# Reordering the hand-over from LayerNorm 1 to the FFN: row-wise transposes, gains, hi/lo splits and first gate/up products

A Trainium2 kernel in raw Bass, reviewed for correctness before it was run.

## The reference

~~~python
import math
import jax, jax.numpy as jnp
from jax import lax
import numpy as np
D_MODEL = 2048
BATCH = 1
SEQ = 256
DEPTH = 1
GRID_W = 64
NA_HEADS = 8
NA_HEAD_DIM = 128
NA_WIDTH = NA_HEADS * NA_HEAD_DIM
NA_MAX_ROWS = 8
NA_COLS = 16
S5_GROUP = 16
S5_GROUPS = 64
S5_WIDTH = S5_GROUP * S5_GROUPS
S5_STATE = 64
D_FF = 256 * (-(-8 * D_MODEL // (3 * 256)))
IN_COLS = 3 * NA_WIDTH + S5_WIDTH + 2 * D_MODEL
LN_EPS = 1e-5
DEEPNORM_ALPHA = (2.0 * DEPTH) ** 0.25
DEEPNORM_BETA = (8.0 * DEPTH) ** -0.25
kernel_name = "hybrid_natten_s5_gated_deepnorm"
def _layer_norm(x, g, b):
    xf = x.astype(jnp.float32)
    mu = jnp.mean(xf, axis=-1, keepdims=True)
    var = jnp.mean(jnp.square(xf - mu), axis=-1, keepdims=True)
    y = (xf - mu) * lax.rsqrt(var + LN_EPS) * g.astype(jnp.float32) + b.astype(jnp.float32)
    return y.astype(x.dtype)
def _neighbourhood_attention(q, k, v, rpb):
    bsz, seq = q.shape[0], q.shape[1]
    rows = seq // GRID_W
    kh = min(NA_MAX_ROWS, rows)
    kw = NA_COLS
    grid = lambda t: t.reshape(bsz, rows, GRID_W, NA_HEADS, NA_HEAD_DIM)
    qg, kg, vg = grid(q), grid(k), grid(v)
    cols = jnp.arange(GRID_W)
    col_start = jnp.clip(cols - kw // 2, 0, GRID_W - kw)
    col_mask = (cols[None, :] >= col_start[:, None]) & (cols[None, :] < col_start[:, None] + kw)
    col_idx = jnp.clip(cols[None, :] - cols[:, None], -(kw - 1), kw - 1) + (NA_COLS - 1)
    rpb32 = rpb.astype(jnp.float32)
    scale = NA_HEAD_DIM ** -0.5
    def row_block(r):
        r0 = jnp.clip(r - kh // 2, 0, rows - kh)
        q_r = lax.dynamic_index_in_dim(qg, r, axis=1, keepdims=False)
        k_b = lax.dynamic_slice_in_dim(kg, r0, kh, axis=1)
        v_b = lax.dynamic_slice_in_dim(vg, r0, kh, axis=1)
        s = jnp.einsum("bqhd,bikhd->bhqik", q_r, k_b).astype(jnp.float32) * scale
        row_idx = r0 + jnp.arange(kh) - r + (NA_MAX_ROWS - 1)
        bias = rpb32[:, row_idx][:, :, col_idx].transpose(0, 2, 1, 3)
        s = jnp.where(col_mask[None, None, :, None, :], s + bias[None], -1e30)
        p = jax.nn.softmax(s.reshape(bsz, NA_HEADS, GRID_W, kh * GRID_W), axis=-1)
        p = p.reshape(s.shape).astype(v.dtype)
        return jnp.einsum("bhqik,bikhd->bqhd", p, v_b)
    out = lax.map(row_block, jnp.arange(rows))
    return out.transpose(1, 0, 2, 3, 4).reshape(bsz, seq, NA_WIDTH)
def _s5_scan(u, a_re, a_im, log_dt, b_re, b_im, c_re, c_im, reverse):
    f32 = jnp.float32
    lam = lax.complex(a_re.astype(f32), a_im.astype(f32))
    dt = jnp.exp(log_dt.astype(f32))[:, None]
    lam_bar = jnp.exp(lam * dt)
    b = lax.complex(b_re.astype(f32), b_im.astype(f32))
    b_bar = ((lam_bar - 1.0) / lam)[..., None] * b
    bu = jnp.einsum("blgc,gpc->blgp", u.astype(jnp.complex64), b_bar)
    a = jnp.broadcast_to(lam_bar, bu.shape)
    def combine(e1, e2):
        a1, s1 = e1
        a2, s2 = e2
        return a1 * a2, a2 * s1 + s2
    _, states = lax.associative_scan(combine, (a, bu), reverse=reverse, axis=1)
    return (jnp.einsum("blgp,gcp->blgc", states.real, c_re.astype(f32))
            - jnp.einsum("blgp,gcp->blgc", states.imag, c_im.astype(f32)))
def setup_inputs(seed: int = 0) -> dict:
    key = jax.random.key(seed)
    ks = jax.random.split(key, 32)
    f32 = jnp.float32
    L = DEPTH
    nrm = lambda k, shape, sc: jax.random.normal(k, shape, f32) * sc
    n = jnp.arange(S5_STATE, dtype=f32)
    return {
        "x": nrm(ks[0], (BATCH, SEQ, D_MODEL), 1.0),
        "w_in": nrm(ks[1], (L, D_MODEL, IN_COLS), D_MODEL ** -0.5),
        "b_gate": nrm(ks[2], (L, 2 * D_MODEL), 0.02),
        "na_rpb": nrm(ks[3], (L, NA_HEADS, 2 * NA_MAX_ROWS - 1, 2 * NA_COLS - 1), 0.1),
        "w_na_out": nrm(ks[4], (L, NA_WIDTH, D_MODEL), NA_WIDTH ** -0.5),
        "s5_a_re": -0.5 + nrm(ks[5], (L, 2, S5_GROUPS, S5_STATE), 0.01),
        "s5_a_im": math.pi * n + nrm(ks[6], (L, 2, S5_GROUPS, S5_STATE), 0.01),
        "s5_log_dt": jax.random.uniform(ks[7], (L, 2, S5_GROUPS), f32, math.log(1e-3), math.log(1e-1)),
        "s5_b_re": nrm(ks[8], (L, 2, S5_GROUPS, S5_STATE, S5_GROUP), (2 * S5_GROUP) ** -0.5),
        "s5_b_im": nrm(ks[9], (L, 2, S5_GROUPS, S5_STATE, S5_GROUP), (2 * S5_GROUP) ** -0.5),
        "s5_c_re": nrm(ks[10], (L, 2, S5_GROUPS, S5_GROUP, S5_STATE), (2 * S5_STATE) ** -0.5),
        "s5_c_im": nrm(ks[11], (L, 2, S5_GROUPS, S5_GROUP, S5_STATE), (2 * S5_STATE) ** -0.5),
        "s5_d": nrm(ks[12], (L, S5_GROUPS, S5_GROUP), 1.0),
        "w_glu": nrm(ks[13], (L, S5_WIDTH, S5_WIDTH), S5_WIDTH ** -0.5),
        "b_glu": nrm(ks[14], (L, S5_WIDTH), 0.02),
        "w_s5_out": nrm(ks[15], (L, S5_WIDTH, D_MODEL), S5_WIDTH ** -0.5),
        "w_out": nrm(ks[16], (L, D_MODEL, D_MODEL), DEEPNORM_BETA * D_MODEL ** -0.5),
        "ln1_g": 1.0 + nrm(ks[17], (L, D_MODEL), 0.02),
        "ln1_b": nrm(ks[18], (L, D_MODEL), 0.02),
        "w_ffn_gate": nrm(ks[19], (L, D_MODEL, D_FF), D_MODEL ** -0.5),
        "w_ffn_up": nrm(ks[20], (L, D_MODEL, D_FF), D_MODEL ** -0.5),
        "w_ffn_down": nrm(ks[21], (L, D_FF, D_MODEL), DEEPNORM_BETA * D_FF ** -0.5),
        "ln2_g": 1.0 + nrm(ks[22], (L, D_MODEL), 0.02),
        "ln2_b": nrm(ks[23], (L, D_MODEL), 0.02),
    }
def reference(x, w_in, b_gate, na_rpb, w_na_out, s5_a_re, s5_a_im, s5_log_dt, s5_b_re, s5_b_im,
              s5_c_re, s5_c_im, s5_d, w_glu, b_glu, w_s5_out, w_out, ln1_g, ln1_b,
              w_ffn_gate, w_ffn_up, w_ffn_down, ln2_g, ln2_b):
    bsz, seq, _ = x.shape
    splits = [NA_WIDTH, 2 * NA_WIDTH, 3 * NA_WIDTH, 3 * NA_WIDTH + S5_WIDTH,
              3 * NA_WIDTH + S5_WIDTH + D_MODEL]
    for l in range(DEPTH):
        proj = x @ w_in[l]
        q, k, v, u, g_att, g_ssm = jnp.split(proj, splits, axis=-1)
        g_att = jax.nn.sigmoid(g_att + b_gate[l, :D_MODEL])
        g_ssm = jax.nn.sigmoid(g_ssm + b_gate[l, D_MODEL:])
        heads = lambda t: t.reshape(bsz, seq, NA_HEADS, NA_HEAD_DIM)
        y_att = _neighbourhood_attention(heads(q), heads(k), heads(v), na_rpb[l]) @ w_na_out[l]
        ug = u.astype(jnp.float32).reshape(bsz, seq, S5_GROUPS, S5_GROUP)
        y_f = _s5_scan(ug, s5_a_re[l, 0], s5_a_im[l, 0], s5_log_dt[l, 0], s5_b_re[l, 0], s5_b_im[l, 0],
                       s5_c_re[l, 0], s5_c_im[l, 0], reverse=False)
        y_b = _s5_scan(ug, s5_a_re[l, 1], s5_a_im[l, 1], s5_log_dt[l, 1], s5_b_re[l, 1], s5_b_im[l, 1],
                       s5_c_re[l, 1], s5_c_im[l, 1], reverse=True)
        y_s = (y_f + y_b + s5_d[l].astype(jnp.float32) * ug).reshape(bsz, seq, S5_WIDTH).astype(x.dtype)
        y_s = jax.nn.gelu(y_s)
        y_s = y_s * jax.nn.sigmoid(y_s @ w_glu[l] + b_glu[l])
        y_ssm = y_s @ w_s5_out[l]
        mix = (g_att * y_att + g_ssm * y_ssm) @ w_out[l]
        h = _layer_norm(DEEPNORM_ALPHA * x + mix, ln1_g[l], ln1_b[l])
        ff = (jax.nn.silu(h @ w_ffn_gate[l]) * (h @ w_ffn_up[l])) @ w_ffn_down[l]
        x = _layer_norm(DEEPNORM_ALPHA * h + ff, ln2_g[l], ln2_b[l])
    return x
_drawn_inputs = setup_inputs
def setup_inputs(seed=0):
    import zlib
    import numpy as np
    out = dict(_drawn_inputs(seed))
    spreads = {}
    factors = {'b_gate': 52.792,
     'na_rpb': 8.0,
     's5_a_re': 64.0,
     's5_a_im': 60.592,
     's5_log_dt': 62.0,
     's5_b_re': 64.0,
     's5_b_im': 64.0,
     's5_c_re': 64.0,
     's5_c_im': 64.0,
     'b_glu': 56.612,
     'ln1_g': 2.712,
     'ln1_b': 2.726,
     'ln2_g': 8.015,
     'ln2_b': 8.153}
    for name, (base, spread) in spreads.items():
        noise = np.random.default_rng([zlib.crc32(name.encode()), seed]).standard_normal(out[name].shape)
        drawn = base * np.exp(spread * noise) if base else spread * noise
        out[name] = __import__('jax').numpy.asarray(drawn.astype(out[name].dtype))
    for name, factor in factors.items():
        out[name] = (out[name] * factor).astype(out[name].dtype)
    return out
~~~

## The kernel before

This version passed the check below.

Parts that the change does not touch are left out, as marked.

~~~python
from contextlib import ExitStack
import numpy as np
import concourse.bass as bass
from concourse import mybir
F32 = mybir.dt.float32
F32R = mybir.dt.float32r
I32 = mybir.dt.int32
ALU = mybir.AluOpType
ACT = mybir.ActivationFunctionType
AX = mybir.AxisListType
P = 128
T = 256
TT = T // P
D = 2048
KD = D // P
HEADS = 8
DH = 128
GRID_W = 64
ROWS = T // GRID_W
NA_ROWS = 8
WIN = 16
NW = HEADS * DH
SW = 1024
KS = SW // P
GROUPS = 64
GC = 16
NS = 64
DFF = 5632
KF = DFF // P
EPS = 1e-5
ALPHA = 2.0 ** 0.25
SCALE = DH ** -0.5
X_TO_W = {0: 0, 3: 1, 5: 2, 7: 3}
LAG_P = 3
LAG = 2
XP = 8
HC = 1024
RING = 6
HIS = 4
SPL = 3
PER_F = 12
TILES = 8
Q = 4
NB = T // Q
AT, BT = 4, 8
BASE = 2 * AT + 2 * BT
O_AC, O_AS, O_BC, O_BS = 0, AT, 2 * AT, 2 * AT + BT
BAND, SHIFT = 160, 96
TOK = np.arange(T).reshape(ROWS, GRID_W).T.reshape(-1)
H_U = 0
H_V = H_U + 2 * KS
H_LOOP = H_V + 2 * KS
H_NA1 = H_LOOP + PER_F * HEADS
H_GLU = H_NA1 + 8
H_NA2 = H_GLU + 8
H_S5O = H_NA2 + 8
H_WO = H_S5O + KD
H_FF = H_WO + 4 * (KD // 2)
H_DN = H_FF + 4 * KF
H_END = H_DN + 4 * (KF // 2)
N_U, N_V, N_LOOP = 0, 8, 12
N_NA1 = N_LOOP + 6 * HEADS
N_GLU, N_NA2, N_S5O = N_NA1 + 8, N_NA1 + 16, N_NA1 + 24
N_WO = N_S5O + KD
N_FF = N_WO + 8
N_DN = N_FF + 2 * KF
U_ORDER = [(0, 0), (1, 0), (2, 0), (0, 1), (1, 1), (2, 1)] + [(n, h) for n in range(3, KS) for h in range(2)]
FF_ORDER = [(0, 0), (1, 0), (2, 0), (3, 0), (0, 1), (1, 1), (2, 1), (3, 1), (4, 0), (4, 1), (5, 0), (5, 1)]
LN2_DVE, LN2_POOL = [0, 1, 2, 4, 5, 6], [3, 7]
LN2_BANKS = (0, 1, 2, 3, 6, 7)
U_EVAC = [i + LAG for i, (_, h) in enumerate(U_ORDER) if h == 1]
EXP_C = [1 / 2, 1 / 6, 1 / 24, 1 / 120, 1 / 720, 1 / 5040]
SIN_C = [-1 / 6, 1 / 120, -1 / 5040, 1 / 362880, -1 / 39916800, 1 / 6227020800]
COS_C = [-1 / 2, 1 / 24, -1 / 720, 1 / 40320, -1 / 3628800, 1 / 479001600]
MAGIC = 12582912.0
LN2_HI, LN2_LO = 0.693359375, -2.12194440e-4
TWO_PI = [6.28125, 0.0019340515136718750, 1.2556659146753e-06]
ROWS_N = tuple((d, j, j + 1 if d else Q - j) for d in range(2) for j in range(Q))
def build(nc, wstream, xT, xtok, b_rows, b_states, c_rows, d_rows, params, bias, cols, lnrows, out):
    ctx = ExitStack()
    with ctx:
        B0 = (nc.sbuf_base + 63) // 32 * 32
        def at(name, shape, dt, kb):
            return nc.alloc_sbuf_tensor_at(name, shape, dt, offset=B0 + int(kb * 1024))
        def sem(name):
            return ctx.enter_context(nc.semaphore(name))
        raw = at("raw", [P, RING, HC], F32, 0)
        wlo = at("wlo", [P, RING, HC], F32R, 0)
        whi = at("whi", [P, HIS, HC], F32R, 24)
        act16 = at("act16", [P, KD, 2, T], F32R, 40)
# ... lines 91 to 128 left out
        qk = at("qk", [P, 2, 2, T], F32, 208.25)
        bm = at("bm", [P, 2, TT, BAND], F32, 212.25)
        S = at("S", [P, TT, T + SHIFT], F32, 214.75)
        PT = at("PT", [P, TT, BAND], F32, 217.5)
        sm = at("sm", [P, 4, TT], F32, 220.25)
        act8b = at("act8b", [P, KS, 2, T], F32R, 130)
        mid = at("mid", [P, KF, 2, T], F32R, 74)
        hp = at("hp", [P, TT, D], F32, 162)
        lnrow = at("lnrow", [P, 2, D], F32, 178)
        ev = at("ev", [P, 4, T], F32, 194)
        ev2 = at("ev2", [P, 4, T], F32, 198)
        hT = at("hT", [P, 2, 2, T], F32, 202)
        mrow = at("mrow", [P, TT, P], F32, 206.25)
        xsum = at("xsum", [P, 4, T], F32, 202)
        gsum = at("gsum", [P, 2, T], F32, 202)
        usum = at("usum", [P, 2, T], F32, 204)
        ps = [ctx.enter_context(nc.psum_tensor(f"bank{i}", [P, 512], F32)) for i in range(8)]
        VB, YB, AB, WB = 3, 5, 6, 7
        u_dram = nc.dram_tensor("u_dram", [P, KS, T], F32, kind="Internal").ap()
        y_dram = nc.dram_tensor("y_dram", [KS, Q, 2 * GC, 4 * NB], F32, kind="Internal").ap()
        lam_dram = nc.dram_tensor("lam_dram", [Q, KS, 2, 2, 4, 2 * NS], F32, kind="Internal").ap()
        lag_dram = nc.dram_tensor("lag_dram", [P, 7 * GC], F32, kind="Internal").ap()
        v_dram = nc.dram_tensor("v_dram", [T, NW], F32, kind="Internal").ap()
        raw_landed = [sem(f"raw_landed{i}") for i in range(RING)]
        hi_ready, lo_ready, w_used = sem("hi_ready"), sem("lo_ready"), sem("w_used")
# ... lines 154 to 201 left out
        block = ctx.enter_context(nc.Block())
        def bank_of(n):
            if n < N_V:
                return n
# ... lines 206 to 228 left out
                return (g_silu, mid_ready)[(n - N_FF) % 2], (n - N_FF) // 2 + 1
            return res_added, 8 + n - N_DN + 1
        def in_blocks(v):
            return v.rearrange("p (j r b) -> p j r b", j=Q, r=ROWS)
        def from_tokens(v):
            return v.rearrange("p (b j r) -> p j r b", j=Q, r=ROWS)
        def in_tokens(v):
            return v.rearrange("p (b j r) -> p b j r", j=Q, r=ROWS)
        def from_blocks(v):
            return v.rearrange("p (j r b) -> p b j r", j=Q, r=ROWS)
        def y_bank(d):
            return ps[WB][:, T:2 * T] if d else ps[YB][:, 0:T]
        def loop_home(f, o):
            if o < 2:
                return qk[:, f % 2, o, :]
            return (ga if o < 4 else gs)[:, 2 * f + o % 2, :]
        @block.sync
        def _(sp):
            def load(m, c):
                if not (isinstance(m, int) and 12 * m + c < RING):
                    sp.wait_ge(w_used, 12 * m + (c - RING + 1))
                sp.dma_start(raw[:, c % RING, :], wstream[bass.ds(12 * m + c, 1), :, :].rearrange("o p n -> p (o n)")
                             ).then_inc(raw_landed[c % RING], 16)
            def stage_u(f):
                for j in range(Q):
# ... lines 254 to 276 left out
            for i in range(XP):
# ... lines 278 to 281 left out
                elif i in X_TO_W:
                    load(0, X_TO_W[i])
            sp.dma_start(col[:, :], cols).then_inc(col_landed, 16)
            sp.dma_start(dmat[:, :, :], d_rows).then_inc(d_landed, 16)
            for c in range(4, H_LOOP):
# ... lines 287 to 336 left out
            for c in range(H_NA1, H_S5O + KD):
                if c == H_S5O:
                    sp.wait_ge(ys_lo, 2)
                if c in (H_S5O, H_S5O + 2, H_S5O + 4, H_S5O + 6):
                    b = slice(256 * (c - H_S5O), 256 * (c - H_S5O) + 512)
                    sp.dma_start(hp[:, :, b], xtok[:, b].rearrange("(t p) n -> p t n", p=P)).then_inc(xtok_landed, 16)
                if c in (H_S5O + 8, H_S5O + 11):
                    n = (c - H_S5O - 8) // 3
# ... lines 345 to 362 left out
            for n, i in enumerate(LN2_DVE):
                sp.wait_ge(ln2_dve, n + 1)
                t, b = i // 4, slice(i % 4 * 512, i % 4 * 512 + (256 if i == LN2_DVE[5] else 512))
                sp.dma_start(out[t * P:(t + 1) * P, b], hp[:, t, b]).then_inc(stored, 16)
            t, b = LN2_DVE[5] // 4, slice(LN2_DVE[5] % 4 * 512 + 256, LN2_DVE[5] % 4 * 512 + 512)
            sp.wait_ge(ln2_dve, 7)
            sp.dma_start(out[t * P:(t + 1) * P, b], hp[:, t, b]).then_inc(stored, 16)
            sp.wait_ge(stored, 16 * len(LN2_DVE) + 16)
            sp.wait_ge(pool_stored, 16 * len(LN2_POOL))
        @block.gpsimd
        def _(pool):
            pool.memset(ident[:, :], 0.0).then_inc(const_step, 1)
            pool.memset(eps1[:, :], EPS).then_inc(const_step, 1)
            pool.wait_ge(const_step, 2)
# ... lines 377 to 380 left out
            pool.memset(sb[:, :, :, :, 0:1], 0.0).then_inc(zeroed, 1)
            pool.memset(lnm[:, :, 7:8], 1.0).then_inc(ones_ready, 1)
            done = [0]
            def step(ins):
# ... lines 385 to 454 left out
        def _(act):
# ... lines 456 to 578 left out
            def attn_hi(f):
                act.wait_ge(pv_done, f + 1)
                act.activation(act8a[:, f, 0, :], ps[AB][:, 0:T], ACT.Copy).then_inc(att_hi, 1)
            def loop_copy(f, o):
                act.wait_ge(w_used, PER_F * f + (H_LOOP + 2 * o + 2))
                if o < 2 and f >= 2:
                    act.wait_ge(sc_ready, f - 1)
                act.activation(loop_home(f, o), ps[bank_of(N_LOOP + o)][:, T:2 * T], ACT.Copy).then_inc(loop_cross, 1)
            for f in range(HEADS):
                for j in range(PER_F):
# ... lines 589 to 602 left out
                    if f == 0:
                        if j == 0:
                            mirror(0)
                        if j == 1:
                            act.wait_ge(w_used, H_V + 16)
                            act.wait_ge(v_stored[0], 16)
                            for t in range(TT):
                                act.activation(vout[:, t, :], ps[bank_of(N_V + 2 + t)][:, :], ACT.Copy).then_inc(uv_copied, 1)
                        if j == 3:
                            store_v(1)
# ... lines 613 to 637 left out
            def cross(n, used):
                act.wait_ge(w_used, used)
                k = n - N_NA1
                if k >= 4:
# ... lines 642 to 647 left out
                    else:
                        act.wait_ge(so_gated, n - 4 - N_S5O + 1)
                act.activation(xsum[:, k % 4, :], ps[bank_of(n)][:, T:2 * T], ACT.Copy).then_inc(x_cross, 1)
            act.wait_ge(col_landed, 16)
            for j in range(8):
# ... lines 653 to 667 left out
                if j in (2, 5):
                    b = j // 5
                    act.wait_ge(gelu_done, b + 1)
                    act.activation(act8b[:, 4 * b:4 * b + 4, 0, :], u[:, 4 * b:4 * b + 4, :], ACT.Copy).then_inc(ys_hi, 1)
                if j >= LAG_P:
                    cross(N_NA1 + j - LAG_P, H_NA1 + j - LAG_P + 1)
                if j == 4:
                    act.wait_ge(loop_copied, 6 * HEADS)
                if j >= 4:
                    for t in (2 * j - 8, 2 * j - 7):
                        g = ga[:, t, :]
                        act.activation(g, g, ACT.Sigmoid, bias=col[:, t:t + 1]).then_inc(ga_sig, 1)
            def glu_act(t):
                act.wait_ge(x_summed, N_GLU - N_NA1 + t + 1)
# ... lines 682 to 685 left out
            def glu_split(t):
                act.wait_ge(glu_y, t + 1)
                act.activation(in_tokens(act8b[:, t, 0, :]), from_blocks(u[:, t, :]), ACT.Copy).then_inc(glu_hi, 1)
            def mix_split(t):
                act.wait_ge(mix_ready, t + 1)
                act.activation(act16[:, t, 0, :], ga[:, t, :], ACT.Copy).then_inc(mix_hi, 1)
            for j in range(8):
                split_hi(0, H_GLU + j)
                t = 8 + j
                act.activation(ga[:, t, :], ga[:, t, :], ACT.Sigmoid, bias=col[:, t:t + 1]).then_inc(ga_sig, 1)
                if j < LAG_P:
                    cross(N_NA1 + 8 - LAG_P + j, H_GLU - LAG_P + j + 1)
# ... lines 698 to 701 left out
            for j in range(8):
# ... lines 703 to 709 left out
                if j == 3:
                    act.wait_ge(w_used, H_NA2)
                if 3 <= j < 7:
                    glu_split(2 * (j - 3))
                    glu_split(2 * (j - 3) + 1)
                for t in (2 * j, 2 * j + 1):
                    act.activation(gs[:, t, :], gs[:, t, :], ACT.Sigmoid, bias=col[:, 16 + t:17 + t]).then_inc(gs_sig, 1)
            for j in range(KD):
                split_hi(0, H_S5O + j)
# ... lines 719 to 727 left out
            def load_sqrt(e):
                if e > 0:
                    act.wait_ge(sqrt_loaded, e)
                act.activation(lnm[:, 0, 5:6], eps1[:, :], ACT.Sqrt).then_inc(sqrt_loaded, 1)
            def mid_split_hi(n, b):
                act.wait_ge(mid_ready, n + 1)
                act.activation(mid[:, bass.ds(n, 1), 0, :], ev2[:, b:b + 1, :], ACT.Copy).then_inc(mid_hi, 1)
            def cross_gate(m, i, b, c):
                act.wait_ge(w_used, 12 * m + (H_FF + c + 1))
                act.activation(gsum[:, b, :], ps[bank_of(N_FF + 2 * i)][:, T:2 * T], ACT.Copy).then_inc(g_cross, 1)
            def cross_up(n, i, b, used):
                act.wait_ge(w_used, used)
                if not isinstance(n, int) or n >= 2:
                    act.wait_ge(mid_ready, n - 1)
                act.activation(usum[:, b, :], ps[bank_of(N_FF + (2 * i + 1) % 6)][:, T:2 * T], ACT.Copy).then_inc(u_cross, 1)
            def gate(n, i, b):
                act.wait_ge(g_summed, n + 1)
                if not isinstance(n, int) or n >= 3:
                    act.wait_ge(mid_ready, n - 2)
                act.activation(ev[:, i, :], gsum[:, b, :], ACT.Silu).then_inc(g_silu, 1)
            def root(ln, t):
                act.wait_ge(var_ready, 2 * ln + t + 1)
                act.activation(lnm[:, t, 4:5], lnm[:, t, 1:2], ACT.Sqrt, bias=eps1[:, :]).then_inc(sd_ready, 1)
            act.wait_ge(const_step, 2)
            load_sqrt(0)
            root(0, 0)
            for c in range(2):
                split_hi(0, H_FF + c)
            root(0, 1)
            def normalise_second(b):
                v = hp[:, 1, b * 512:(b + 1) * 512]
                act.activation(v, v, ACT.Identity, scale=lnm[:, 1, 2:3], bias=lnm[:, 1, 3:4]).then_inc(norm_second, 1)
            act.wait_ge(ln_step, 4)
            normalise_second(1)
            for g in range(8):
                t = 2 * g
                act.wait_ge(hT_psum, g + 1)
                if g >= 2:
                    act.wait_ge(hT_lo, g - 1)
                act.activation(hT[:, g % 2, 0, :], ps[4 + g % 2][:, 0:T], ACT.Identity, scale=col[:, 40 + t:41 + t],
                               bias=col[:, 56 + t:57 + t]).then_inc(hT_f32, 1)
                act.wait_ge(hT_f32, g + 1)
                act.wait_ge(hT_odd, g + 1)
                act.activation(act16[:, 2 * g:2 * g + 2, 0, :], hT[:, g % 2, :, :], ACT.Copy).then_inc(hT_hi, 1)
                if g in (3, 5):
                    split_hi(0, H_FF + 2 + (g - 3) // 2)
            for c in range(4, 12):
                split_hi(0, H_FF + c)
                if c == 6:
                    cross_gate(0, 0, 0, 4)
                if c == 7:
                    gate(0, 0, 0)
                    cross_up(0, 0, 0, H_FF + 6)
                if c == 8:
                    mid_split_hi(0, 0)
                    cross_gate(0, 1, 1, 6)
                if c == 9:
                    gate(1, 1, 1)
                    cross_up(1, 1, 1, H_FF + 8)
# ... lines 787 to 818 left out
            load_sqrt(1)
            act.wait_ge(ln_step, 4)
            root(1, 0)
            for t in range(TT):
                act.wait_ge(ln2_turned, t + 1)
                if t == 0:
                    act.wait_ge(mrow_zero, 1)
                act.activation(mrow[0:2, t, :], ps[4][0:2, t * P:(t + 1) * P], ACT.Copy).then_inc(mrow_ready, 1)
                act.wait_ge(ln_step, 6 + 2 * t)
                v = hp[:, t, 1536:D]
                act.activation(v, v, ACT.Identity, scale=lnm[:, t, 2:3], bias=lnm[:, t, 6:7]).then_inc(ln2_norm, 1)
                if t == 0:
                    root(1, 1)
            for n, i in enumerate(LN2_POOL):
                t, b = i // 4, slice(i % 4 * 512, i % 4 * 512 + 512)
                act.wait_ge(ln2_pool, n + 1)
                act.dma_start(out[t * P:(t + 1) * P, b], hp[:, t, b]).then_inc(pool_stored, 16)
        @block.vector
        def _(dve):
            def split_lo(m, c):
                dve.wait_ge(hi_ready, 12 * m + (c + 1))
                dve.tensor_tensor(wlo[:, c % RING, :], raw[:, c % RING, :], whi[:, c % HIS, :].bitcast(F32), ALU.subtract
                                  ).then_inc(lo_ready, 1)
            def low(o, full, hi, s):
                dve.tensor_tensor(o, full, hi.bitcast(F32), ALU.subtract).then_inc(s, 1)
            done = [0]
# ... lines 845 to 1120 left out
            def loop_add(f, o):
                v = loop_home(f, o)
                dve.wait_ge(loop_cross, 6 * f + o + 1)
                dve.tensor_tensor(v, ps[bank_of(N_LOOP + o)][:, 0:T], v, ALU.add).then_inc(loop_copied, 1)
            dve.wait_ge(col_landed, 16)
            for f in range(HEADS):
# ... lines 1127 to 1154 left out
            def add_cross(n):
                k = n - N_NA1
                dve.wait_ge(x_cross, k + 1)
                dve.tensor_tensor(xsum[:, k % 4, :], ps[bank_of(n)][:, 0:T], xsum[:, k % 4, :], ALU.add).then_inc(x_summed, 1)
            def na_mult(t):
                k = t if t < 8 else t + 8
# ... lines 1161 to 1226 left out
            def add_residual(n, h, t, b):
                if b == 3 and t == 0:
                    dve.wait_ge(first_row, 1 if n < N_DN else 2)
                else:
                    dve.wait_ge(w_used, h + 1)
                v = hp[:, t, b * 512:(b + 1) * 512]
                dve.scalar_tensor_tensor(out=v, in0=v, scalar=ALPHA, in1=ps[bank_of(n)][:, :], op0=ALU.mult, op1=ALU.add
                                         ).then_inc(res_added, 1)
            def block_stats(n, t, b):
                dve.wait_ge(*taken(n))
                dve.bn_stats(stats[:, t, b, :], hp[:, t, b * 512:(b + 1) * 512]).then_inc(stat_ready, 1)
            def times_gain(t, b):
                v = hp[:, t, b * 512:(b + 1) * 512]
                dve.wait_ge(stat_ready, 8 + 2 * b + t + 1)
                dve.tensor_tensor(v, v, lnrow[:, 0, b * 512:(b + 1) * 512], ALU.mult).then_inc(ln2_gain, 1)
            def variance(ln, t):
                dve.wait_ge(stat_ready, 8 * ln + 7 + t)
                dve.bn_aggr(lnm[:, t, 0:2], stats[:, t, :, :].rearrange("p a b -> p (a b)")).then_inc(var_ready, 1)
            def scale_shift(ln, t):
                o = 6 if ln else 3
                dve.wait_ge(sd_ready, 2 * ln + t + 1)
                dve.reciprocal(lnm[:, t, 2:3], lnm[:, t, 4:5]).then_inc(ln_step, 1)
                dve.wait_ge(ln_step, 4 * ln + 2 * t + 1)
                dve.scalar_tensor_tensor(out=lnm[:, t, o:o + 1], in0=lnm[:, t, 0:1], scalar=-1.0, in1=lnm[:, t, 2:3],
                                         op0=ALU.mult, op1=ALU.mult).then_inc(ln_step, 1)
            for j in range(32):
                split_lo(0, H_WO + j)
                if j < LAG_P:
                    s5o_evac(KD - LAG_P + j)
                if j < LAG_P + 2:
                    mix_low(KD - LAG_P - 2 + j)
                if j == 4:
                    dve.wait_ge(xtok_landed, 64)
                if j % 8 == 1 and j > 8:
                    for t in range(TT):
                        b = j // 8 - 1
                        residual(N_WO + 2 * b + t, H_WO + 8 * b + 7, t, b)
            def normalise(b, rows):
                for t in rows:
                    v = hp[:, t, b * 512:(b + 1) * 512]
                    dve.tensor_scalar(v, v, lnm[:, t, 2:3], lnm[:, t, 3:4], ALU.mult, ALU.add).then_inc(norm_ready, 1)
            def gain_odd(g):
                t = 2 * g + 1
                dve.wait_ge(hT_psum, g + 1)
                if g > 1:
                    dve.wait_ge(hT_lo, g - 1)
                dve.tensor_scalar(hT[:, g % 2, 1, :], ps[6 + g % 2][:, 0:T], col[:, 40 + t:41 + t], col[:, 56 + t:57 + t],
                                  ALU.mult, ALU.add).then_inc(hT_odd, 1)
            residual(N_WO + 6, H_WO + 31, 0, 3)
            variance(0, 0)
            scale_shift(0, 0)
            dve.wait_ge(ln_step, 2)
            normalise(0, [0])
            split_lo(0, H_FF)
            residual(N_WO + 7, H_WO + 31, 1, 3)
            variance(0, 1)
            normalise(1, [0])
            scale_shift(0, 1)
            dve.wait_ge(ln_step, 4)
            normalise(0, [1])
            gain_odd(0)
            for g in range(8):
                if g < 7:
                    gain_odd(g + 1)
                dve.wait_ge(hT_hi, g + 1)
                low(act16[:, 2 * g:2 * g + 2, 1, :], hT[:, g % 2, :, :], act16[:, 2 * g:2 * g + 2, 0, :], hT_lo)
                if g < 2:
                    normalise(2 + g, range(TT))
                if g in (3, 4, 6):
                    split_lo(0, H_FF + 1 + (g - 2) // 2)
            def ff(m, p, count=3):
                for i in range(count):
                    for q in range(4):
                        split_lo(m, H_FF + 4 * i + q)
                        if q == 1:
                            up(3 * m + i - 1, (i - 1) % 3, (p + i + 1) % 2)
                        if q == 3:
                            gate_sum(3 * m + i, i, (p + i) % 2)
                            mid_low(3 * m + i - 1, (i - 1) % 3)
            def gate_sum(n, i, b):
                dve.wait_ge(g_cross, n + 1)
                dve.tensor_tensor(gsum[:, b, :], ps[bank_of(N_FF + 2 * i)][:, 0:T], gsum[:, b, :], ALU.add
# ... lines 1309 to 1364 left out
                dve.wait_ge(ln2_gain, 6)
                for h in range(2 if n == 5 else 1):
                    w = 256 if n == 5 else 512
                    v = hp[:, t, b.start + h * w:b.start + (h + 1) * w]
                    dve.scalar_tensor_tensor(out=v, in0=v, scalar=lnm[:, t, 2:3], in1=ps[LN2_BANKS[n]][:, h * w:(h + 1) * w],
                                             op0=ALU.mult, op1=ALU.add).then_inc(ln2_dve, 1)
        @block.tensor
        def _(pe):
            def wait_split(m, c):
                pe.wait_ge(lo_ready, 12 * m + (c + 1))
            def wait_high(m, c):
                pe.wait_ge(hi_ready, 12 * m + (c + 1))
            def prod_w(m, c, act, k0, kn, bank, start, stop, ready=None):
                sh, sl = c % HIS, c % RING
                for i in range(kn):
                    if ready:
                        ready(k0 + i)
                    both = act[:, k0 + i, :, :].rearrange("p h n -> p (h n)")
                    pe.matmul(bank[:, :], whi[:, sh, i * P:(i + 1) * P], both, start=start and i == 0, stop=stop and i == kn - 1)
                wait_split(m, c)
                for i in range(kn):
                    mm = pe.matmul(bank[:, 0:T], wlo[:, sl, i * P:(i + 1) * P], act[:, k0 + i, 0, :], start=False,
                                   stop=stop and i == kn - 1, skip_group_check=True)
                mm.then_inc(w_used, 1)
            def prod_b(c, act, k0, banks, start, stop):
                sh, sl = c % HIS, c % RING
                for n in range(2 * TT):
                    t, i = n % 2, n // 2
                    hi, lo = whi[:, sh, i * 512:(i + 1) * 512], wlo[:, sl, i * 512:(i + 1) * 512]
                    a = act[:, k0 + i, 0, t * P:(t + 1) * P]
                    b = act[:, k0 + i, 1, t * P:(t + 1) * P]
                    pe.matmul(banks[t][:, :], a, hi, start=start and i == 0, stop=False)
                    pe.matmul(banks[t][:, :], a, lo, start=False, stop=False)
                    mm = pe.matmul(banks[t][:, :], b, hi, start=False, stop=stop and i == 1)
                mm.then_inc(w_used, 1)
            def prod_b_rows(c0, act, k0, banks, between=None):
                for t in range(TT):
                    for m in range(SPL):
                        c = c0 + m
                        sh, sl = c % HIS, c % RING
                        if t == 0:
                            wait_split(0, c)
                        for i in range(2):
                            hi, lo = whi[:, sh, i * 512:(i + 1) * 512], wlo[:, sl, i * 512:(i + 1) * 512]
                            a = act[:, k0 + 2 * m + i, 0, t * P:(t + 1) * P]
                            b = act[:, k0 + 2 * m + i, 1, t * P:(t + 1) * P]
                            pe.matmul(banks[t][:, :], a, hi, start=False, stop=False)
                            pe.matmul(banks[t][:, :], a, lo, start=False, stop=False)
                            mm = pe.matmul(banks[t][:, :], b, hi, start=False, stop=m == SPL - 1 and i == 1)
                        if t == 1:
                            mm.then_inc(w_used, 1)
                            if between and m == SPL - 2:
                                between()
                    if t == 0:
                        mm.then_inc(first_row, 1)
            def wait_bank(n):
                o = bank_before(n)
                if o is not None:
                    pe.wait_ge(*taken(o))
            def x_split(kt):
                if kt % 2 == 0:
                    pe.wait_ge(x_lo, kt // 2 + 1)
                if kt == 4:
                    wait_high(0, 0)
            def keep_busy(bank, count):
                for i in range(count):
                    pe.matmul(bank[:, 0:T], S[:, 0, 0:P], S[:, 0, 0:T], start=True, stop=True)
# ... lines 1432 to 1442 left out
            def turn_lam():
# ... lines 1444 to 1446 left out
                for i in range(4):
                    mm = pe.transpose(ps[WB][:, i * P:(i + 1) * P],
                                      lp[:, i % 2, i // 2 * 2:i // 2 * 2 + 2, :].rearrange("p n g -> p (n g)"), ident[:, :])
                mm.then_inc(lam_turned, 1)
            def blocks(f):
                if f == 0:
# ... lines 1453 to 1466 left out
                for q in range(4):
                    mm = pe.matmul(ps[WB][32 * q:32 * q + 32, 3 * GC:4 * GC], ident[:, 32 * q:32 * q + 32], dmat[:, f, :],
                                   start=False, stop=True, skip_group_check=True)
                mm.then_inc(w_round, 1)
            def s5_in(f):
                pe.wait_ge(u4_staged[f % 2], 64 * (f // 2) + 64)
# ... lines 1473 to 1477 left out
                for n in range(8):
                    q, r = n // 2, n % 2
                    o = r * 4 * NB + q * NB
                    for g, d in ((0, 0), (1, 1), (0, 1), (1, 0)):
# ... lines 1482 to 1484 left out
                        if n == 7 and d != g:
                            mm.then_inc(v_ready, 1)
            def s5_out(f):
                pe.wait_ge(tb_staged, 64 * f + 64)
# ... lines 1489 to 1499 left out
                for q in range(4):
                    for r in range(2):
                        for g, d in ((0, 0), (1, 1), (0, 1), (1, 0)):
# ... lines 1503 to 1505 left out
                            mm = pe.matmul(y_bank(d)[o, q * NB:q * NB + NB], c.rearrange("p j n -> p (j n)"), v[:, ::-1] if d else v,
                                           start=q == 0 and r == 0 and g != d, stop=q == 3 and r == 1, skip_group_check=True)
                mm.then_inc(y_done, 1)
            def scores(f):
                pe.wait_ge(loop_copied, 6 * f + 2)
                if f > 0:
                    pe.wait_ge(att_lo, f)
                for t in range(TT):
                    mm = pe.matmul(ps[AB][:, t * BAND:(t + 1) * BAND], qk[:, f % 2, 0, t * P:(t + 1) * P],
                                   qk[:, f % 2, 1, t * SHIFT:t * SHIFT + BAND],
                                   start=True, stop=True)
                mm.then_inc(sc_ready, 1)
            def transposes(f):
                pe.wait_ge(p_ready, 2 * f + 2)
# ... lines 1520 to 1523 left out
                mm = pe.transpose(ps[AB][:, BAND + P:BAND + T], flat[:, T + P:2 * T], ident[:, :])
                mm.then_inc(tr_ready, 1)
            def attend(f):
                pe.wait_ge(pt_ready, f + 1)
                pe.wait_ge(v_staged[f % 2], 16 * (f // 2) + 16)
                for b in range(TT):
                    mm = pe.matmul(ps[AB][:, SHIFT * b:SHIFT * b + BAND], vcur[:, f % 2, b, :], PT[:, b, :], start=b == 0, stop=b == TT - 1,
                                   skip_group_check=True)
                mm.then_inc(pv_done, 1)
            for j in range(16):
                n = N_V + 2 * (j // 8)
# ... lines 1535 to 1545 left out
            for f in range(HEADS):
                for j in range(PER_F):
# ... lines 1548 to 1568 left out
                    if j == 10 and f == HEADS - 1:
                        attend(f)
            def last_head(kt):
                if kt == HEADS - 1:
                    pe.wait_ge(att_lo, HEADS)
# ... lines 1574 to 1589 left out
                if j == 0:
                    pe.wait_ge(glu_lo, KS)
                prod_w(0, H_S5O + j, act8b, 0, 8, ps[bank_of(N_S5O + j)], True, True)
            for j in range(32 - SPL):
                n = N_WO + 2 * (j // 8)
                if j % 8 == 0:
                    wait_bank(n)
                    wait_bank(n + 1)
                wait_split(0, H_WO + j)
                if j < 8:
                    pe.wait_ge(mix_lo, 2 * j + 2)
                prod_b(H_WO + j, act16, 2 * (j % 8), [ps[bank_of(n)], ps[bank_of(n + 1)]], j % 8 == 0, j % 8 == 7)
            prod_b_rows(H_WO + 32 - SPL, act16, 16 - 2 * SPL, [ps[bank_of(N_WO + 6)], ps[bank_of(N_WO + 7)]])
            def h_rows(g):
                pe.wait_ge(norm_ready, (3, 3, 5, 7)[g // 2])
                if g >= 2:
                    pe.wait_ge(norm_second, 1)
                if g < 2:
                    pe.wait_ge(res_added, 8)
                else:
                    pe.wait_ge(hT_f32, g - 1)
                    pe.wait_ge(hT_odd, g - 1)
                for e in range(2):
                    for t in range(TT):
                        mm = pe.transpose(ps[4 + 2 * e + g % 2][:, t * P:(t + 1) * P],
                                          hp[:, t, (2 * g + e) * P:(2 * g + e + 1) * P], ident[:, :])
                mm.then_inc(hT_psum, 1)
            def h_split(kt):
                if kt % 2 == 0:
                    if 2 <= kt < 8:
                        h_rows(2 + kt // 2)
                    pe.wait_ge(hT_lo, kt // 2 + 1)
            pe.wait_ge(res_added, 6)
            keep_busy(ps[0], 9)
            for g in range(3):
                h_rows(g)
            for c, (o, h) in enumerate(FF_ORDER):
                if h == 0:
                    wait_bank(N_FF + o)
                wait_high(0, H_FF + c)
                prod_w(0, H_FF + c, act16, 8 * h, 8, ps[bank_of(N_FF + o)], h == 0, h == 1,
                       h_split if o == 0 else None)
                if c < 2:
                    h_rows(6 + c)
            def ff(m, count=3):
                for i in range(count):
                    for q in range(4):
                        n = N_FF + 2 * i + q // 2
                        if q % 2 == 0:
                            pe.wait_ge(g_silu if q == 0 else mid_ready, 3 * m + (i - 2))
                        wait_high(m, H_FF + 4 * i + q)
                        prod_w(m, H_FF + 4 * i + q, act16, 8 * (q % 2), 8, ps[bank_of(n)], q % 2 == 0, q % 2 == 1)
            with pe.Fori(1, KF // 3) as m:
                ff(m)
            ff(KF // 3, KF % 3)
            def turn_shift(t):
                pe.wait_ge(ln_step, 6 + 2 * t)
                pe.transpose(ps[4][0:2, t * P:(t + 1) * P], lnm[:, t, 6:8], ident[:, :]).then_inc(ln2_turned, 1)
            for j in range(4 * (KF // 2) - SPL):
                b, i = divmod(j, KF // 2)
                n = N_DN + 2 * b
                if i == 0:
                    wait_bank(n)
                    wait_bank(n + 1)
                wait_split(0, H_DN + j)
                if b == 0:
                    pe.wait_ge(mid_lo, 2 * i + 2)
                prod_b(H_DN + j, mid, 2 * i, [ps[bank_of(n)], ps[bank_of(n + 1)]], i == 0, i == KF // 2 - 1)
            prod_b_rows(H_END - SPL, mid, KF - 2 * SPL, [ps[bank_of(N_DN + 6)], ps[bank_of(N_DN + 7)]], lambda: turn_shift(0))
            pe.wait_ge(ones_ready, 1)
            pe.wait_ge(ln2_landed, 48)
            for n, i in enumerate(LN2_DVE):
                t, b = i // 4, slice(i % 4 * 512, i % 4 * 512 + 512)
                if n == 3:
                    turn_shift(1)
                pe.wait_ge(mrow_ready, t + 1)
                pe.matmul(ps[LN2_BANKS[n]][:, :], mrow[:, t, :], lnrow[:, 1, b], start=True, stop=True).then_inc(ln2_row, 1)
def kernel(**inputs):
    import concourse.bacc as bacc
    from concourse.bass_utils import run_bass_kernel_spmd
    a = {n: np.asarray(v) for n, v in inputs.items()}
# ... lines 1671 to 1723 left out
    args = {n: nc.dram_tensor(n, v.shape, F32, kind="ExternalInput").ap() for n, v in arrays.items()}
    out = nc.dram_tensor("out", (T, D), F32, kind="ExternalOutput").ap()
# ... lines 1726 to 1731 left out
~~~

## The change

The change shortens the gap between the output projection and the FFN. The first half of `h` is transposed, scaled and split in four parts, one 128-token row and four column tiles each, so row 0 can proceed while row 1 is still being normalised. The first three FFN chunks accumulate part by part through `hi_part` and `low_part`. The second half of `h` keeps the pairwise scheme, with its normalisation moved to the scalar engine.

~~~diff
--- before.py
+++ after.py
@@ -74,8 +74,9 @@
 COS_C = [-1 / 2, 1 / 24, -1 / 720, 1 / 40320, -1 / 3628800, 1 / 479001600]
 MAGIC = 12582912.0
 LN2_HI, LN2_LO = 0.693359375, -2.12194440e-4
 TWO_PI = [6.28125, 0.0019340515136718750, 1.2556659146753e-06]
+PART_ACT, PART_DVE = (2, 6, 8, 10), (2, 2, 4, 6)
 ROWS_N = tuple((d, j, j + 1 if d else Q - j) for d in range(2) for j in range(Q))
 def build(nc, wstream, xT, xtok, b_rows, b_states, c_rows, d_rows, params, bias, cols, lnrows, out):
     ctx = ExitStack()
     with ctx:
@@ -137,8 +138,9 @@
         lnrow = at("lnrow", [P, 2, D], F32, 178)
         ev = at("ev", [P, 4, T], F32, 194)
         ev2 = at("ev2", [P, 4, T], F32, 198)
         hT = at("hT", [P, 2, 2, T], F32, 202)
+        hTq = at("hTq", [P, 2, 4, P], F32, 202)
         mrow = at("mrow", [P, TT, P], F32, 206.25)
         xsum = at("xsum", [P, 4, T], F32, 202)
         gsum = at("gsum", [P, 2, T], F32, 202)
         usum = at("usum", [P, 2, T], F32, 204)
@@ -237,8 +239,12 @@
         def from_blocks(v):
             return v.rearrange("p (j r b) -> p b j r", j=Q, r=ROWS)
         def y_bank(d):
             return ps[WB][:, T:2 * T] if d else ps[YB][:, 0:T]
+        def part_home(m, i):
+            if m == 1:
+                return ps[5][:, i * P:(i + 1) * P]
+            return ps[4 + i // 2 * 2 + m % 2][:, i % 2 * P:(i % 2 + 1) * P]
         def loop_home(f, o):
             if o < 2:
                 return qk[:, f % 2, o, :]
             return (ga if o < 4 else gs)[:, 2 * f + o % 2, :]
@@ -747,32 +753,64 @@
                 act.activation(ev[:, i, :], gsum[:, b, :], ACT.Silu).then_inc(g_silu, 1)
             def root(ln, t):
                 act.wait_ge(var_ready, 2 * ln + t + 1)
                 act.activation(lnm[:, t, 4:5], lnm[:, t, 1:2], ACT.Sqrt, bias=eps1[:, :]).then_inc(sd_ready, 1)
+            def normalise_late(t, b):
+                v = hp[:, t, 512 * b:512 * b + 512]
+                act.activation(v, v, ACT.Identity, scale=lnm[:, t, 2:3], bias=lnm[:, t, 3:4]).then_inc(norm_second, 1)
+            def gain_part(m, i):
+                k = 4 * (m % 2) + i
+                act.wait_ge(hT_psum, m + 1)
+                if m >= 2:
+                    act.wait_ge(hT_lo, m - 1)
+                act.activation(hTq[:, m % 2, i, :], part_home(m, i), ACT.Identity, scale=col[:, 40 + k:41 + k],
+                               bias=col[:, 56 + k:57 + k]).then_inc(hT_f32, 1)
+            def part_hi(m):
+                t, k0 = m // 2, 4 * (m % 2)
+                act.wait_ge(hT_f32, PART_ACT[m])
+                act.wait_ge(hT_odd, PART_DVE[m])
+                act.activation(act16[:, k0:k0 + 4, 0, t * P:(t + 1) * P], hTq[:, m % 2, :, :], ACT.Copy).then_inc(hT_hi, 1)
             act.wait_ge(const_step, 2)
             load_sqrt(0)
+            split_hi(0, H_FF)
             root(0, 0)
-            for c in range(2):
-                split_hi(0, H_FF + c)
+            split_hi(0, H_FF + 1)
+            for i in range(2):
+                gain_part(0, i)
+            part_hi(0)
+            for i in range(3):
+                gain_part(1, i)
             root(0, 1)
-            def normalise_second(b):
-                v = hp[:, 1, b * 512:(b + 1) * 512]
-                act.activation(v, v, ACT.Identity, scale=lnm[:, 1, 2:3], bias=lnm[:, 1, 3:4]).then_inc(norm_second, 1)
-            act.wait_ge(ln_step, 4)
-            normalise_second(1)
-            for g in range(8):
+            gain_part(1, 3)
+            part_hi(1)
+            split_hi(0, H_FF + 2)
+            for m in (2, 3):
+                for i in range(2):
+                    gain_part(m, i)
+                part_hi(m)
+            for b in (2, 3):
+                for t in range(TT):
+                    normalise_late(t, b)
+            split_hi(0, H_FF + 3)
+            def gain_even(g):
                 t = 2 * g
                 act.wait_ge(hT_psum, g + 1)
-                if g >= 2:
-                    act.wait_ge(hT_lo, g - 1)
+                act.wait_ge(hT_lo, g - 1)
                 act.activation(hT[:, g % 2, 0, :], ps[4 + g % 2][:, 0:T], ACT.Identity, scale=col[:, 40 + t:41 + t],
                                bias=col[:, 56 + t:57 + t]).then_inc(hT_f32, 1)
-                act.wait_ge(hT_f32, g + 1)
-                act.wait_ge(hT_odd, g + 1)
+            def pair_hi(g):
+                act.wait_ge(hT_f32, PART_ACT[3] + g - 3)
+                act.wait_ge(hT_odd, PART_DVE[3] + g - 3)
                 act.activation(act16[:, 2 * g:2 * g + 2, 0, :], hT[:, g % 2, :, :], ACT.Copy).then_inc(hT_hi, 1)
-                if g in (3, 5):
-                    split_hi(0, H_FF + 2 + (g - 3) // 2)
-            for c in range(4, 12):
+            gain_even(4)
+            gain_even(5)
+            for g in range(4, 8):
+                pair_hi(g)
+                if g < 6:
+                    gain_even(g + 2)
+                if g == 5:
+                    split_hi(0, H_FF + 4)
+            for c in range(5, 12):
                 split_hi(0, H_FF + c)
                 if c == 6:
                     cross_gate(0, 0, 0, 4)
                 if c == 7:
@@ -1264,37 +1302,60 @@
             def normalise(b, rows):
                 for t in rows:
                     v = hp[:, t, b * 512:(b + 1) * 512]
                     dve.tensor_scalar(v, v, lnm[:, t, 2:3], lnm[:, t, 3:4], ALU.mult, ALU.add).then_inc(norm_ready, 1)
+            def gain_part(m, i):
+                k = 4 * (m % 2) + i
+                dve.wait_ge(hT_psum, m + 1)
+                if m >= 2:
+                    dve.wait_ge(hT_lo, m - 1)
+                dve.tensor_scalar(hTq[:, m % 2, i, :], part_home(m, i), col[:, 40 + k:41 + k], col[:, 56 + k:57 + k],
+                                  ALU.mult, ALU.add).then_inc(hT_odd, 1)
+            def part_low(m):
+                t, k0 = m // 2, 4 * (m % 2)
+                dve.wait_ge(hT_hi, m + 1)
+                low(act16[:, k0:k0 + 4, 1, t * P:(t + 1) * P], hTq[:, m % 2, :, :], act16[:, k0:k0 + 4, 0, t * P:(t + 1) * P], hT_lo)
             def gain_odd(g):
                 t = 2 * g + 1
                 dve.wait_ge(hT_psum, g + 1)
-                if g > 1:
-                    dve.wait_ge(hT_lo, g - 1)
+                dve.wait_ge(hT_lo, g - 1)
                 dve.tensor_scalar(hT[:, g % 2, 1, :], ps[6 + g % 2][:, 0:T], col[:, 40 + t:41 + t], col[:, 56 + t:57 + t],
                                   ALU.mult, ALU.add).then_inc(hT_odd, 1)
+            def pair_low(g):
+                dve.wait_ge(hT_hi, g + 1)
+                low(act16[:, 2 * g:2 * g + 2, 1, :], hT[:, g % 2, :, :], act16[:, 2 * g:2 * g + 2, 0, :], hT_lo)
+            split_lo(0, H_FF)
             residual(N_WO + 6, H_WO + 31, 0, 3)
             variance(0, 0)
             scale_shift(0, 0)
             dve.wait_ge(ln_step, 2)
             normalise(0, [0])
-            split_lo(0, H_FF)
+            normalise(1, [0])
+            for i in (2, 3):
+                gain_part(0, i)
             residual(N_WO + 7, H_WO + 31, 1, 3)
             variance(0, 1)
-            normalise(1, [0])
+            part_low(0)
             scale_shift(0, 1)
             dve.wait_ge(ln_step, 4)
             normalise(0, [1])
-            gain_odd(0)
-            for g in range(8):
-                if g < 7:
-                    gain_odd(g + 1)
-                dve.wait_ge(hT_hi, g + 1)
-                low(act16[:, 2 * g:2 * g + 2, 1, :], hT[:, g % 2, :, :], act16[:, 2 * g:2 * g + 2, 0, :], hT_lo)
-                if g < 2:
-                    normalise(2 + g, range(TT))
-                if g in (3, 4, 6):
-                    split_lo(0, H_FF + 1 + (g - 2) // 2)
+            normalise(1, [1])
+            part_low(1)
+            for i in (2, 3):
+                gain_part(2, i)
+            part_low(2)
+            for i in (2, 3):
+                gain_part(3, i)
+            part_low(3)
+            split_lo(0, H_FF + 1)
+            gain_odd(4)
+            split_lo(0, H_FF + 2)
+            gain_odd(5)
+            split_lo(0, H_FF + 3)
+            for g in range(4, 8):
+                pair_low(g)
+                if g < 6:
+                    gain_odd(g + 2)
             def ff(m, p, count=3):
                 for i in range(count):
                     for q in range(4):
                         split_lo(m, H_FF + 4 * i + q)
@@ -1373,15 +1434,16 @@
             def wait_split(m, c):
                 pe.wait_ge(lo_ready, 12 * m + (c + 1))
             def wait_high(m, c):
                 pe.wait_ge(hi_ready, 12 * m + (c + 1))
-            def prod_w(m, c, act, k0, kn, bank, start, stop, ready=None):
+            def prod_w(m, c, act, k0, kn, bank, start, stop, ready=None, parts=False):
                 sh, sl = c % HIS, c % RING
                 for i in range(kn):
                     if ready:
                         ready(k0 + i)
                     both = act[:, k0 + i, :, :].rearrange("p h n -> p (h n)")
-                    pe.matmul(bank[:, :], whi[:, sh, i * P:(i + 1) * P], both, start=start and i == 0, stop=stop and i == kn - 1)
+                    pe.matmul(bank[:, :], whi[:, sh, i * P:(i + 1) * P], both, start=start and i == 0, stop=stop and i == kn - 1,
+                              skip_group_check=parts)
                 wait_split(m, c)
                 for i in range(kn):
                     mm = pe.matmul(bank[:, 0:T], wlo[:, sl, i * P:(i + 1) * P], act[:, k0 + i, 0, :], start=False,
                                    stop=stop and i == kn - 1, skip_group_check=True)
@@ -1396,26 +1458,26 @@
                     pe.matmul(banks[t][:, :], a, hi, start=start and i == 0, stop=False)
                     pe.matmul(banks[t][:, :], a, lo, start=False, stop=False)
                     mm = pe.matmul(banks[t][:, :], b, hi, start=False, stop=stop and i == 1)
                 mm.then_inc(w_used, 1)
-            def prod_b_rows(c0, act, k0, banks, between=None):
+            def prod_b_rows(c0, act, k0, banks, between):
                 for t in range(TT):
                     for m in range(SPL):
                         c = c0 + m
                         sh, sl = c % HIS, c % RING
                         if t == 0:
                             wait_split(0, c)
                         for i in range(2):
+                            if t == 1 and 2 * m + i in between:
+                                between[2 * m + i]()
                             hi, lo = whi[:, sh, i * 512:(i + 1) * 512], wlo[:, sl, i * 512:(i + 1) * 512]
                             a = act[:, k0 + 2 * m + i, 0, t * P:(t + 1) * P]
                             b = act[:, k0 + 2 * m + i, 1, t * P:(t + 1) * P]
                             pe.matmul(banks[t][:, :], a, hi, start=False, stop=False)
                             pe.matmul(banks[t][:, :], a, lo, start=False, stop=False)
                             mm = pe.matmul(banks[t][:, :], b, hi, start=False, stop=m == SPL - 1 and i == 1)
                         if t == 1:
                             mm.then_inc(w_used, 1)
-                            if between and m == SPL - 2:
-                                between()
                     if t == 0:
                         mm.then_inc(first_row, 1)
             def wait_bank(n):
                 o = bank_before(n)
@@ -1598,40 +1660,77 @@
                 wait_split(0, H_WO + j)
                 if j < 8:
                     pe.wait_ge(mix_lo, 2 * j + 2)
                 prod_b(H_WO + j, act16, 2 * (j % 8), [ps[bank_of(n)], ps[bank_of(n + 1)]], j % 8 == 0, j % 8 == 7)
-            prod_b_rows(H_WO + 32 - SPL, act16, 16 - 2 * SPL, [ps[bank_of(N_WO + 6)], ps[bank_of(N_WO + 7)]])
-            def h_rows(g):
-                pe.wait_ge(norm_ready, (3, 3, 5, 7)[g // 2])
-                if g >= 2:
-                    pe.wait_ge(norm_second, 1)
-                if g < 2:
-                    pe.wait_ge(res_added, 8)
+            def h_part(m):
+                t, k0 = m // 2, 4 * (m % 2)
+                pe.wait_ge(norm_ready, m + 1)
+                if m == 0:
+                    pe.wait_ge(res_added, 4)
+                if m >= 2:
+                    pe.wait_ge(hT_f32, PART_ACT[m - 2])
+                    pe.wait_ge(hT_odd, PART_DVE[m - 2])
+                for i in range(4):
+                    mm = pe.transpose(part_home(m, i), hp[:, t, (k0 + i) * P:(k0 + i + 1) * P], ident[:, :])
+                mm.then_inc(hT_psum, 1)
+            def h_pair(g):
+                if g < 6:
+                    pe.wait_ge(norm_second, TT)
+                    pe.wait_ge(hT_f32, PART_ACT[g - 2])
+                    pe.wait_ge(hT_odd, PART_DVE[g - 2])
                 else:
-                    pe.wait_ge(hT_f32, g - 1)
-                    pe.wait_ge(hT_odd, g - 1)
+                    pe.wait_ge(norm_second, 2 * TT)
+                    pe.wait_ge(hT_f32, PART_ACT[3] + g - 5)
+                    pe.wait_ge(hT_odd, PART_DVE[3] + g - 5)
                 for e in range(2):
                     for t in range(TT):
                         mm = pe.transpose(ps[4 + 2 * e + g % 2][:, t * P:(t + 1) * P],
                                           hp[:, t, (2 * g + e) * P:(2 * g + e + 1) * P], ident[:, :])
                 mm.then_inc(hT_psum, 1)
-            def h_split(kt):
-                if kt % 2 == 0:
-                    if 2 <= kt < 8:
-                        h_rows(2 + kt // 2)
-                    pe.wait_ge(hT_lo, kt // 2 + 1)
-            pe.wait_ge(res_added, 6)
-            keep_busy(ps[0], 9)
-            for g in range(3):
-                h_rows(g)
-            for c, (o, h) in enumerate(FF_ORDER):
+            def hi_part(c, m):
+                t, k0 = m // 2, 4 * (m % 2)
+                rows = slice(t * P, (t + 1) * P)
+                o = ps[bank_of(N_FF + c)][:, :].rearrange("p (h n) -> p h n", h=2)[:, :, rows]
+                pe.wait_ge(hi_ready, H_FF + c + 1)
+                pe.wait_ge(hT_lo, m + 1)
+                for k in range(k0, k0 + 4):
+                    pe.matmul(o, whi[:, (H_FF + c) % HIS, k * P:(k + 1) * P], act16[:, k, :, rows], start=t == 0 and k == 0,
+                                   stop=False, skip_group_check=True)
+            def low_part(c):
+                wait_split(0, H_FF + c)
+                for k in range(8):
+                    mm = pe.matmul(ps[bank_of(N_FF + c)][:, 0:T], wlo[:, (H_FF + c) % RING, k * P:(k + 1) * P], act16[:, k, 0, :],
+                                   start=False, stop=False, skip_group_check=True)
+                mm.then_inc(w_used, 1)
+            def h_split(k):
+                if k % 2 == 0:
+                    pe.wait_ge(hT_lo, k // 2 + 1)
+            prod_b_rows(H_WO + 32 - SPL, act16, 16 - 2 * SPL, [ps[bank_of(N_WO + 6)], ps[bank_of(N_WO + 7)]], {5: lambda: h_part(0)})
+            h_part(1)
+            pe.wait_ge(res_added, 7)
+            keep_busy(ps[0], 3)
+            for c in range(2):
+                hi_part(c, 0)
+            h_part(2)
+            h_part(3)
+            for c in range(2):
+                hi_part(c, 1)
+            for m in range(2):
+                hi_part(2, m)
+            for m in (2, 3):
+                for c in range(3):
+                    hi_part(c, m)
+            h_pair(4)
+            for c in range(3):
+                low_part(c)
+                h_pair(5 + c)
+            for c in range(3, len(FF_ORDER)):
+                o, h = FF_ORDER[c]
                 if h == 0:
                     wait_bank(N_FF + o)
                 wait_high(0, H_FF + c)
                 prod_w(0, H_FF + c, act16, 8 * h, 8, ps[bank_of(N_FF + o)], h == 0, h == 1,
-                       h_split if o == 0 else None)
-                if c < 2:
-                    h_rows(6 + c)
+                       h_split if (o, h) == (0, 1) else None, o < 3)
             def ff(m, count=3):
                 for i in range(count):
                     for q in range(4):
                         n = N_FF + 2 * i + q // 2
@@ -1654,9 +1753,9 @@
                 wait_split(0, H_DN + j)
                 if b == 0:
                     pe.wait_ge(mid_lo, 2 * i + 2)
                 prod_b(H_DN + j, mid, 2 * i, [ps[bank_of(n)], ps[bank_of(n + 1)]], i == 0, i == KF // 2 - 1)
-            prod_b_rows(H_END - SPL, mid, KF - 2 * SPL, [ps[bank_of(N_DN + 6)], ps[bank_of(N_DN + 7)]], lambda: turn_shift(0))
+            prod_b_rows(H_END - SPL, mid, KF - 2 * SPL, [ps[bank_of(N_DN + 6)], ps[bank_of(N_DN + 7)]], {2 * SPL - 2: lambda: turn_shift(0)})
             pe.wait_ge(ones_ready, 1)
             pe.wait_ge(ln2_landed, 48)
             for n, i in enumerate(LN2_DVE):
                 t, b = i // 4, slice(i % 4 * 512, i % 4 * 512 + 512)
~~~

## The check

The check is the build for the chip, then a run in the instruction-level simulator with its race detector on. The run must end, and the outputs must be finite and agree with the reference within bounds. The ways it can end:

A. it passes
B. a data race: two accesses to the same memory (SBUF, PSUM or DRAM) that nothing orders, a PSUM bank conflict among them
C. a semaphore race: a wait that different increments can meet, or an increment or clear that is not ordered with a wait and can change what the wait sees
D. deadlock or hang: instructions wait on each other for ever, whether the build finds the cycle, the simulator stops, or the run times out
E. NaN or inf turns up in an output or on the way
F. wrong values: finite, but they differ from the reference by more than the check allows
G. a read of memory that was never written or still holds another tile's data, or an access out of bounds
H. the build refuses the kernel: no space, an operand or instruction that the hardware rules do not allow, or a check of the builder such as low-precision accumulation
I. the chip stops the program with an error

## The review, before the run

**Deadlock and counts (highest risk).**
- ACT increments `hT_f32` 2, 4, 2, 2 times for parts 0–3, then once per pair. The running totals 2, 6, 8, 10, then 11–14 match `PART_ACT`.
- DVE increments `hT_odd` 2, 0, 2, 2, then once per pair: 2, 2, 4, 6, then 7–10. These match `PART_DVE`.
- `pair_hi(4)` needs 10+4-3 = 11 and 6+4-3 = 7, which is correct. `hT_psum`, `hT_hi` and `hT_lo` still end at 8.
- `h_part(0)` sits inside `prod_b_rows` at index 5 and waits for `norm_ready` 1. That needs `first_row` (already signalled after t=0), `split_hi(0, H_FF)` and `root(0, 0)`. `split_hi(0, H_FF)` needs chunk H_FF-4, which the preceding loop finished. There is no cycle.
- `split_hi(H_FF+1)` needs chunk H_FF-3, counted at t=1, m=0, before `h_part(0)`. `split_hi(H_FF+3)` needs w_used H_FF, reached before `h_part(1)`. `split_hi(H_FF+4)` needs `low_part(0)`.
- The late chain `gain_even(6)` → `pair_low(4)` → `split_lo(H_FF+3)` → `split_hi(H_FF+3)` resolves, since that split precedes `gain_even(4)` on ACT.
- `w_used`, `hi_ready` and `lo_ready` still advance in chunk order.

**PSUM banks 4–7.**
- Parts 0 and 2 use banks 4 (ACT reads) and 6 (DVE reads). Part 1 uses only bank 5, read by ACT. Part 3 uses banks 5 and 7.
- `h_part(2)` waits 2/2, `h_part(3)` waits 6/2, `h_pair(4)` waits 8/4, `h_pair(5)` waits 10/6. Each covers every earlier reader of its banks.
- `bank_of` is partly hidden. The waits `res_added` 4 and 7 fit N_WO+0..3 in banks 4–7 and N_WO+4..6 in banks 0–2. `norm_ready` 1 already implies `res_added` 7. N_FF+3 keeps its `wait_bank`.

**Accumulation by parts.**
- `hi_part` has `start=t == 0 and k == 0`, so one start per bank. The later t=1 columns are written without start.
- By the Trainium skill's page "PSUM — Partial Sum Buffer", a start clears the written-bits of the whole bank, so t=1 first overwrites and then accumulates. `attend` already relies on this with `start=b == 0` and a second window shifted by `SHIFT`.
- `keep_busy` precedes the start in bank 0, so its residue does no harm.
- Chunks 4–6 finish these banks with `parts=True`, so the group check is skipped consistently.

**Shared SBUF.**
- `hTq` aliases `hT`; slot m%2 has the same bytes as slot g%2. Part or pair n waits for `hT_lo` n-1, meaning the slot's previous user is split.
- `xsum` overlaps too, but every mix split precedes the last WO products, hence `hT_psum`.
- `act16` still holds the mix. Part 0 writes k 0–3 while the last WO products read only k 14–15, so they are disjoint.
- Interleaved t=0 reads and t=1 writes of `act16` touch different bytes.
- `whi` slots for chunks 0–2 survive until `low_part`.

**Normalisation.**
- `norm_ready` 1–4 follow (t,b) = (0,0), (0,1), (1,0), (1,1), exactly parts 0–3.
- `norm_second` 2 and 4 cover blocks 2 and 3, which `h_pair` 4–5 and 6–7 read.
- `normalise_late` lost its explicit `ln_step` wait. ACT has already passed `hT_psum` 4, which requires `norm_ready` 4 and therefore `dve.wait_ge(ln_step, 4)`.

**Same-engine hazards.** `part_hi` waits on its own `hT_f32`. `part_low` is ordered after the DVE gains through `hT_hi`. Gains wait on `hT_lo` before reusing a slot.

**Shapes and other callers.** `o` and `act16[:, k, :, rows]` are both [128, 2, 128] inside one bank. `between` at `2 * SPL - 2` keeps `turn_shift(0)` where it was. Arithmetic changes only in which engine normalises and which applies the gain.

**Least trusted place.** Code left out, probably on gpsimd, must apply the LN1 gain to `hp` after the transposes. A final wait `hT_psum` 8 remains right. A per-block wait such as 2b+2 would now release row 1 too early, and a wait for the old `norm_ready` total of 7 would hang, since it now stops at 4. Nothing visible shows either.

A 0.79, B 0.08, C 0.01, D 0.05, E 0.01, F 0.03, G 0.01, H 0.02, I 0.00.

Forecast: A

## The result

The version passed the check. It also gave the right result on a Trainium2 chip.

## Why

The version passes, and the row-wise hand-over rests on a few places that had to agree. The slips named below were not run.

**Accumulation in parts.** `hi_part` uses `start=t == 0 and k == 0`. The t=1 columns of each bank are therefore first written without a start.
- The Trainium skill's page "PSUM — Partial Sum Buffer" says a start clears the written-bits of the whole bank in the quadrants it touches, so the t=1 columns overwrite first and add afterwards.
- The parts run in the order 0, 1 (t=0), then 2, 3 (t=1), so in each bank the one start that `hi_part` makes comes first.
- With `start=k == 0`, part 2 would clear the bits over the t=0 partial sums. `low_part` and later products would then overwrite those sums instead of adding, which gives finite wrong values.

**Order of the first split against the first root.** The change moves `split_lo(0, H_FF)` on DVE ahead of `residual(N_WO + 6, ...)` and `variance(0, 0)`. It also moves `split_hi(0, H_FF)` on ACT ahead of `root(0, 0)`.
- The two moves belong together.
- Suppose ACT had kept `root(0, 0)` first. It would wait for `var_ready`, which DVE raises only after `split_lo`. DVE would sit in `split_lo`, waiting for the `hi_ready` that ACT raises after `root`. That is a deadlock.

**Transposes inside `prod_b_rows`.** `h_part(0)` is called under `t == 1`, at index 5. It waits for `norm_ready` 1, which needs `first_row`, and PE raises that at the end of t=0. Called inside t=0, PE would wait on its own later increment.

After index 5 starts, only k = 15 is still to be read for row 1. `part_hi(0)` writes k 0–3, so the two do not meet.

**Transposes against the splits.** On DVE, `gain_odd(4)` stands before `split_lo(0, H_FF + 2)`. On PE, `h_pair(4)` stands before `low_part(2)`. Had `h_pair(4)` and the pairs behind it come after `low_part(2)`, PE would wait for `lo_ready` while DVE waited for `hT_psum` 5.

**Banks 4–7.**
- `part_home` puts parts 0 and 2 in banks 4 and 6, part 1 in bank 5 alone, and part 3 in banks 5 and 7.
- ACT reads the lower bank and DVE the upper. ACT alone reads part 1, so in these parts and pairs the two engines do not read one bank together.
- Writers wait on `PART_ACT = (2, 6, 8, 10)` and `PART_DVE = (2, 2, 4, 6)`. These equal the real running totals, since ACT makes four gains in part 1 and DVE none.
- A table of (2, 4, 6, 8) for ACT would let `h_part(3)` write bank 5 while ACT still had the last gain of part 1 to read. The first three stand before `root(0, 1)`, which `norm_ready` 4 already needs.

**`hTq` and `hT`.** They share bytes slot by slot. From n = 2 on, part or pair n waits for `hT_lo` n-1, which means the user two steps back has been fully split.

**Late normalisation.** The loop has `b` outside `t`, so `norm_second` 2 means both rows of block 2 and 4 means both rows of block 3. With the loops swapped, `h_pair(4)` could read row 1 before it was normalised.

The dropped wait on `ln_step` 4 is replaced by a chain. ACT has passed `hT_psum` 4, which needs `norm_ready` 4, which DVE raises after `dve.wait_ge(ln_step, 4)`.

**What the evidence does not settle.** The code left out includes `split_hi`, most of `bank_of` and whatever later multiplies `hp` by the LN1 gain. The pass shows that those lines agree with the new counts, not by which line. No run isolates any single place above.

## On a chip

A simulator pass alone leaves open the real engine timing behind the waits and the chip's own treatment of written-bits and PSUM collisions, which the skill's PSUM page describes from measurements. Here the stated result adds that a Trainium2 run gave the right values; how many runs were made, and under which timings, is not shown.

## The review in hindsight

The forecast was right. The deciding step was counting the uneven gains: "The running totals 2, 6, 8, 10, then 11–14 match `PART_ACT`", together with "2, 0, 2, 2" for DVE. Those totals carry both the bank reuse and the reads before `part_hi`. The second deciding step tied `start=t == 0 and k == 0` to the bank-wide clearing of written-bits.

The chain that replaces the dropped `ln_step` wait was followed to its end rather than assumed.

One detail is loose. The review says the last WO products "read only k 14–15". With `k0` = 10 and the call before index 5, only k = 15 remains for row 1. The conclusion that the accesses are disjoint is unaffected.

The place it trusted least, a consumer of `hT_psum` or `norm_ready` in lines left out, was a fair reserve. The pass shows that those lines hold.

## What to carry to other kernels

When work is cut into uneven parts, write out the running total of each semaphore per engine and compare it with every wait, since a wait by part index is no longer proportional. When two engines' instruction lists are reordered together, check each moved wait against what now stands before its producer on the other engine. When one PSUM bank is filled by column parts, check in each quadrant the parts write that the first matmul issued there carries the start, and that no other start touches that quadrant while a part there is still to be added to, because a start clears the written-bits of the whole bank in the quadrants it touches. When an explicit wait is dropped, name the chain of other waits that replaces it.
